# A transformer block: RWKV mixing, attention, spatial gating and gated feed-forward

A Trainium2 kernel in Tile, and a series of changes to it. Each change is traced through the code, then its result is given.

The kernel normalises 512 tokens, runs dense projections, the RWKV chain, attention and spatial gating on them, then the output projection and a gated feed-forward layer. Each weight unit is loaded into `wf`, split into `wh` and `wl`, and multiplied in three float32r products, while ACT, DVE and GpSimd do the rest. `tc.manual_schedule` leaves PE in code order, and `Order` interleaves generators into that order by a modelled clock `od.t` and named signals. PSUM's eight banks are shared by tag: `acc`, `rb` and `sb` have two buffers each, `yb` and `ob` one. Data dependencies and slot releases are tracked by the framework, so a tile's first write waits until a slot of its tag is free.

## The inputs

The reference program's inputs, by name, type and shape:

~~~text
x: float32 [1, 512, 1024]
pre_mix_g: float32 [1, 1024]
w_in: float32 [1, 1024, 3072]
rwkv_mu: float32 [1, 1408]
rwkv_w0: float32 [1, 384]
rwkv_w2: float32 [1, 64, 384]
rwkv_a0: float32 [1, 384]
rwkv_a2: float32 [1, 64, 384]
rwkv_g2: float32 [1, 128, 384]
rwkv_k_k: float32 [1, 384]
rwkv_k_a: float32 [1, 384]
rwkv_r_k: float32 [1, 6, 64]
rwkv_lnx_g: float32 [1, 384]
rwkv_lnx_b: float32 [1, 384]
gmlp_ln_g: float32 [1, 256]
gmlp_ln_b: float32 [1, 256]
gmlp_w_s: float32 [1, 4, 128, 128]
gmlp_b_s: float32 [1, 4, 128]
w_out: float32 [1, 1024, 1024]
post_mix_g: float32 [1, 1024]
pre_ffn_g: float32 [1, 1024]
w_ffn_in: float32 [1, 1024, 5632]
w_ffn_out: float32 [1, 2816, 1024]
post_ffn_g: float32 [1, 1024]
~~~

## The kernel

This version passes the check below. Parts that the changes do not touch are left out, as marked.

~~~python
import math
from contextlib import ExitStack
import concourse.bass as bass
import concourse.tile as tile
from concourse import mybir
from concourse._compat import with_exitstack
F32 = mybir.dt.float32
F32R = mybir.dt.float32r
BF = mybir.dt.bfloat16
AF = mybir.ActivationFunctionType
OP = mybir.AluOpType
AX = mybir.AxisListType
S = 512
D = 1024
KB = D // 128
NB = S // 128
HD = 64
DR = 384
NP = 3
CH = 64
NC = S // CH
FF = 2816
FB = FF // 128
A_COLS = 1408
T_INV = 29000.0
T_TURN = 9500.0
L_R, L_A, L_X = 1100.0, 1200.0, 1200.0
Q0, K0, V0 = 1408, 1792, 2176
U0, G0 = 2560, 2816
NEG = -1.0e30
PRI_W = 20000
PRI_R = 4000
C1 = -0.5 * math.exp(-0.5)
GELU_C = math.sqrt(2.0 / math.pi)
class Order:
    def __init__(self, tc):
        self.tc, self.t, self.side, self.events = tc, 0.0, [], {}
    def spend(self, cols, dt):
        self.t += max(0.42 * cols, 107.0) if dt == F32R else 0.84 * cols if dt == F32 else 0.42 * cols
    def signal(self, name, after=0.0):
        self.events[name] = self.t + after
    def add(self, gen, rank, high=0):
        self.side.append([rank, len(self.side), 0.0, gen, high])
        self.side.sort(key=lambda s: s[:2])
    def when(self, s):
        return self.events.get(s[2], math.inf) if isinstance(s[2], str) else s[2]
    def step(self, s):
        with self.tc.high_priority(offset=s[4]):
            try:
                r = next(s[3])
                s[2] = r if isinstance(r, str) else self.t + r
            except StopIteration:
                self.side.remove(s)
    def pump(self):
        while True:
            s = next((s for s in self.side if self.when(s) <= self.t), None)
            if s is None:
                return
            self.step(s)
    def until(self, name=None):
        self.pump()
        while self.side if name is None else name not in self.events:
            s = min(self.side, key=self.when)
            assert self.when(s) < math.inf, (name, [x[2] for x in self.side])
            self.t = max(self.t, self.when(s))
            self.pump()
        if name is not None:
            self.t = max(self.t, self.events[name])
            self.pump()
@with_exitstack
def block_kernel(ctx: ExitStack, tc: tile.TileContext, x, pre_mix_g, w_in, rwkv_mu, rwkv_w0, rwkv_w2,
# ... lines 72 to 77 left out
    class pe:
        @staticmethod
        def matmul(out_, lhsT, rhs, **kw):
            n = 1
            for e in rhs.shape[1:]:
                n *= e
            od.spend(n, rhs.dtype)
            return nc.tensor.matmul(out_, lhsT, rhs, **kw)
        @staticmethod
        def transpose(out_, in_, idn):
            od.spend(in_.shape[0], F32)
            return nc.tensor.transpose(out_, in_, idn)
    ctx.enter_context(tc.manual_schedule(engines={mybir.EngineType.PE}))
    const = ctx.enter_context(tc.tile_pool(name="const", bufs=1))
    wpool = ctx.enter_context(tc.tile_pool(name="wpool", bufs=2))
    ps = ctx.enter_context(tc.tile_pool(name="ps", bufs=1, space=bass.MemoryType.PSUM))
    def bank(name, bufs):
        return ps.tile([128, 512], F32, name=name, bufs=bufs)
    def acc():
        return bank("acc", 2)
    def rb():
        return bank("rb", 2)
    def yb():
        return bank("yb", 1)
    def sb():
        return bank("sb", 2)
    def ob():
        return bank("ob", 1)
    x_rows = x[0].rearrange("(t p) d -> p t d", p=128)
    out_rows = out[0].rearrange("(t p) d -> p t d", p=128)
    def ct(shape, name, dt=F32):
        return const.tile(shape, dt, name=name)
    def brow(ap, n, parts=128):
        return bass.AP(tensor=ap.tensor, offset=ap.offset, ap=[[0, parts], [1, n]])
    def w_load(src, ks, c0, nc_):
        n = (ks.stop - ks.start + (ks.step or 1) - 1) // (ks.step or 1) * nc_
        t = wpool.tile([128, 1024], F32, name="wf")[:, :n]
        sp.dma_start(t.rearrange("p (k c) -> p k c", c=nc_),
                     src.rearrange("(k p) c -> p k c", p=128)[:, ks, c0:c0 + nc_])
        return t
    wspool = ctx.enter_context(tc.tile_pool(name="wsplit", bufs=2))
    class Feed:
        def __init__(self, specs, pools=(wspool,), on_pool=(), halve=False):
            self.specs, self.pools, self.on_pool, self.halve = specs, pools, on_pool, halve
            self.pos, self.ready = 0, []
        def load(self):
            i = self.pos
            self.pos += 1
            return i, w_load(*self.specs[i])
        def split(self, it):
            i, t = it
            sp_ = self.pools[i % len(self.pools)]
            h = sp_.tile([128, 1024], F32R, name="wh")[:, :t.shape[1]]
            l = sp_.tile([128, 1024], F32R, name="wl")[:, :t.shape[1]]
            n = t.shape[1]
            eng = pool if i in self.on_pool else dve
            cuts = [slice(0, n)] if not self.halve else [slice(0, n // 2), slice(n // 2, n)]
            for c in cuts:
                act.activation(h[:, c], t[:, c], AF.Copy)
# ... lines 137 to 139 left out
        def next(self):
            with tc.high_priority(offset=PRI_W):
                if not self.ready:
                    self.split(self.load())
                return self.ready.pop(0)
    def fm_cols(c0):
        return (w_in[0], slice(0, 8), c0, 128)
    A_ORDER = [9, 3, 0, 4, 1, 5, 2, 6, 7, 8]
    specs = [fm_cols(128 * j) for j in A_ORDER]
    specs += [(w_in[0], slice(2 * i, 2 * i + 2), V0, DR) for i in range(4)]
    specs += [fm_cols(Q0), fm_cols(K0), fm_cols(1280), fm_cols(Q0 + 128), fm_cols(K0 + 128),
              (w_in[0], slice(0, 4), G0, 256), (w_in[0], slice(4, 8), G0, 256), fm_cols(Q0 + 256), fm_cols(K0 + 256),
              fm_cols(U0), fm_cols(U0 + 128)]
    feed = Feed(specs, on_pool=[1, 3, 5, 7, 9] + list(range(10, len(specs))), halve=True)
    NPR = 32
    prow = ct([NPR, 128], "prow")
    grow0 = ct([KB, 128], "grow0")
    act.dma_start(grow0, pre_mix_g[0].rearrange("(r c) -> r c", c=128))
    def rows_in(r0, ap, n):
        sp.dma_start(prow[r0:r0 + n, :], ap.rearrange("(r c) -> r c", c=128))
    ident = ct([128, 128], "ident")
    pool.memset(ident, 1.0)
    pool.affine_select(out=ident, in_=ident, pattern=[[1, 128]], compare_op=OP.is_equal, fill=0.0,
                       base=0, channel_multiplier=-1)
    mhalf = ct([128, 32], "mhalf")
    pool.memset(mhalf, -0.5)
    h1 = const.tile([128, KB, S], F32R, name="bigh")
    l1 = const.tile([128, KB, S], F32R, name="bigl")
    ss = ct([128, 4], "ss")
    rs = ct([128, 4], "rs")
    cols = ct([128, NPR], "cols")
    gcol = ct([128, KB], "gcol")
    p0 = ExitStack()
    p0p = p0.enter_context(tc.tile_pool(name="p0", bufs=1))
    xt = p0p.tile([128, NB, D], F32, name="xt")
    junk = p0p.tile([128, D], BF, name="junk")
    with tc.high_priority(offset=2 * PRI_W):
        for t in range(2):
            sp.dma_start(xt[:, t, :], x_rows[:, t, :])
        first = [feed.load() for _ in range(2)]
        for t in range(2, NB):
            sp.dma_start(xt[:, t, :], x_rows[:, t, :])
        rows_in(0, rwkv_mu[0], 11)
# ... lines 183 to 191 left out
        dve.tensor_copy(gcol, pc)
        def norm_x(th):
            for t in range(2 * th, 2 * th + 2):
                act.activation(junk, xt[:, t, :], AF.Square, scale=1.0 / 32, accum_out=ss[:, t:t + 1])
                dve.tensor_scalar(rs[:, t:t + 1], ss[:, t:t + 1], 1e-6, None, op0=OP.add)
                pool.tensor_tensor(rs[:, t:t + 1], rs[:, t:t + 1], mhalf[:, 0:1], op=OP.pow)
                dve.tensor_scalar(xt[:, t, :], xt[:, t, :], rs[:, t:t + 1], None, op0=OP.mult)
        def turn_x(th):
            tk = slice(256 * th, 256 * th + 256)
            for k in range(KB):
                pt = (rb if k % 2 else sb)()[:, :256]
                for t in range(2):
                    pe.transpose(pt[:, t * 128:(t + 1) * 128], xt[:, 2 * th + t, k * 128:(k + 1) * 128], ident)
                act.activation(h1[:, k, tk], pt, AF.Copy, scale=gcol[:, k:k + 1])
                dve.scalar_tensor_tensor(l1[:, k, tk], pt, gcol[:, k:k + 1], h1[:, k, tk].bitcast(F32),
                                         op0=OP.mult, op1=OP.subtract)
                yield 250.0
# ... lines 209 to 214 left out
    def second_half():
        yield 3000.0
        yield from turn_x(1)
        pc = ob()[:, :32]
        pe.transpose(pc, prow, ident[:32, :32])
        dve.tensor_copy(cols, pc)
        od.signal("x")
# ... lines 222 to 240 left out
    keep = ph1.enter_context(tc.tile_pool(name="keep", bufs=1))
    def kt(shape, name, dt=F32):
        return keep.tile(shape, dt, name=name)
# ... lines 244 to 290 left out
    att = ph1.enter_context(tc.tile_pool(name="att", bufs=1))
    ar = keep.tile([128, NP, NC, 2, CH], F32, name="ar")
    bkt = keep.tile([128, NP * NC, 128], F32, name="bkt")
    p4 = keep.tile([128, NP * NC, 2, 2, CH], F32, name="p4")
    sv = keep.tile([128, NP, NC, 2, CH], F32, name="sv")
    bb = keep.tile([128, NP, S], F32, name="bb")
    sg = keep.tile([128, S], F32, name="sg")
    pcc = keep.tile([128, NP, NC], F32, name="pcc")
    qT = att.tile([128, 3, S], F32, name="qT")
    kT = att.tile([128, 3, S], F32, name="kT")
    u2 = att.tile([128, 2, S], F32, name="u2")
    vt = att.tile([128, NB, DR], F32, name="vt")
    vg = att.tile([128, NB, 256], F32, name="vg")
    wst = att.tile([128, 4, 128], F32, name="wst")
    wsr = att.tile([128, 4, 128], F32, name="gt")
    act.dma_start(wsr, gmlp_w_s[0].rearrange("g t s -> t g s"))
    bsb = att.tile([128, 2, 128], F32, name="bsb")
    for g in range(4):
        act.dma_start(bsb[64 * (g % 2):64 * (g % 2) + 64, g // 2, :], brow(gmlp_b_s[0, g], 128, 64))
    lng = att.tile([128, 256], F32, name="lng")
    lnb = att.tile([128, 256], F32, name="lnb")
# ... lines 312 to 314 left out
    RT = [qT[:, p, :] for p in range(NP)]
    KT = [vt.rearrange("p t c -> p (t c)")[:, S * p:S * p + S] for p in range(NP)]
    VT = [kT[:, p, :] for p in range(NP)]
    RKT = [u2[:, 0, :], u2[:, 1, :], vg[:, 0:2, :].rearrange("p t c -> p (t c)")]
    prep = ExitStack()
    pr = prep.enter_context(tc.tile_pool(name="prep", bufs=1))
    wdad = pr.tile([128, S], F32, name="wdad")
    eps_ = [pr.tile([128, NC, CH + 1], F32, name="ep%d" % i) for i in range(2)]
    for e in eps_:
        pool.memset(e[:, :, 0:1], 1.0)
    def dense_fm():
        wh, wl = feed.next()
        wh = wh.rearrange("p (k c) -> p k c", k=KB)
        wl = wl.rearrange("p (k c) -> p k c", k=KB)
        p = acc()
        for k in range(KB):
            pe.matmul(p, wh[:, k], h1[:, k], start=(k == 0), stop=False)
            pe.matmul(p, wh[:, k], l1[:, k], start=False, stop=False)
            pe.matmul(p, wl[:, k], h1[:, k], start=False, stop=(k == KB - 1))
            if k < KB - 1:
                od.pump()
        return p
    def dense_tm(units, n, per, banks):
        ps_ = [f() for f in banks]
        nk = KB // units
        for i in range(units):
            wh, wl = feed.next()
            wh = wh.rearrange("p (k c) -> p k c", k=nk)
            wl = wl.rearrange("p (k c) -> p k c", k=nk)
            for t in range(NB):
                tk = slice(128 * t, 128 * t + 128)
                p = ps_[t // per][:, n * (t % per):n * (t % per) + n]
                for kk in range(nk):
                    k = nk * i + kk
                    pe.matmul(p, h1[:, k, tk], wh[:, kk], start=(k == 0 and t % per == 0), stop=False,
                              skip_group_check=True)
                    pe.matmul(p, h1[:, k, tk], wl[:, kk], start=False, stop=False, skip_group_check=True)
                    pe.matmul(p, l1[:, k, tk], wh[:, kk], start=False, stop=(k == KB - 1), skip_group_check=True)
                    if i < units - 1 or t < NB - 1 or kk < nk - 1:
                        od.pump()
        return ps_
    def shift(p, j, dst):
        act.activation(dst, p, AF.Copy, scale=omu[:, j:j + 1])
        dve.scalar_tensor_tensor(dst[:, 1:], p[:, :S - 1], cols[:, MU + j:MU + j + 1], dst[:, 1:],
                                 op0=OP.mult, op1=OP.add)
    def v3(t):
        return t.rearrange("p (c s) -> p c s", c=NC)
    def pt2(name, bufs=2):
        return pr.tile([128, S], F32, name=name, bufs=bufs)
    HR = [slice(0, 64), slice(64, 128)]
    ens, tas, k2s, rxs = {}, {}, {}, {}
    def decay(p):
        pc_ = slice(128 * p, 128 * p + 128)
        ep = eps_[p % 2]
        pz = sb()
        pe.matmul(pz, lora[0:64, pc_], wdad[0:64, :], start=True, stop=True)
        pa = sb()
        pe.matmul(pa, lora[64:128, pc_], wdad[64:128, :], start=True, stop=True)
        ld = pt2("ld", 1)
        act.activation(ld, pz, AF.Tanh, bias=half[:, p:p + 1], scale=0.5)
        tas[p] = ta = pt2("ta")
        act.activation(ta, pa, AF.Tanh, bias=half[:, 3 + p:4 + p], scale=0.5)
        dve.tensor_scalar(ld, ld, C1, C1, op0=OP.mult, op1=OP.add)
        lc = pt2("lc", 1)
        dve.tensor_tensor_scan(lc, cmask.rearrange("p c s -> p (c s)"), ld, 0.0, op0=OP.mult, op1=OP.add)
        act.activation(ep[:, :, 1:], v3(lc), AF.Exp)
        ens[p] = en = pt2("en")
        act.activation(en, lc, AF.Exp, scale=-1.0)
        pool.tensor_scalar(pcc[:, p, :], ep[:, :, CH], 1.0, 0.0, op0=OP.mult, op1=OP.add)
    def norms():
        yield "wdad"
        for p in range(NP):
            if p == 2:
                yield "pairs0"
            decay(p)
            yield "k%d" % p
            k = KT[p]
            sq = pt2("sq")
            act.activation(sq, k, AF.Square, scale=cols[:, KK + p:KK + p + 1])
            yield 900.0
            pn = ob()
            for t in range(NB):
                pe.matmul(pn[:, 2 * t:2 * t + 2], sq[:, 128 * t:128 * t + 128], hsel, start=True, stop=True)
            rn = pr.tile([128, 8], F32, name="rn", bufs=2)
            dve.tensor_scalar(rn, pn[:, 0:8], 1e-24, None, op0=OP.max)
            pool.tensor_tensor(rn, rn, mhalf[:, 0:8], op=OP.pow)
            rxs[p] = rx = pt2("rx")
            act.copy(rx.rearrange("p (a i) -> p a i", a=8), rn.unsqueeze(2).to_broadcast([128, 8, 64]))
            k2s[p] = k2 = pt2("k2")
            dve.tensor_scalar(k2, tas[p], kah[:, p:p + 1], kao[:, p:p + 1], op0=OP.mult, op1=OP.add)
            dve.tensor_tensor(k2, k2, k, op=OP.mult)
            od.signal("norm%d" % p, 3300.0)
            yield 0.0
    def products():
        for p in range(NP):
            yield "norm%d" % p
            pr_ = ob()
            for t in range(NB):
                pe.transpose(pr_[:, 128 * t:128 * t + 128], rxs[p][:, 128 * t:128 * t + 128], ident)
            ta, ep, en, k2 = tas[p], eps_[p % 2], ens[p], k2s[p]
            kn = pt2("kn", 1)
            dve.scalar_tensor_tensor(kn, KT[p], cols[:, KK + p:KK + p + 1], pr_, op0=OP.mult, op1=OP.mult)
            dve.scalar_tensor_tensor(ar[:, p, :, 0, :], v3(kn), -1.0, ep[:, :, 0:CH], op0=OP.mult, op1=OP.mult)
            dve.scalar_tensor_tensor(kn, kn, 0.5, en, op0=OP.mult, op1=OP.mult)
            bk = pr.tile([128, NC, 2, CH], F32, name="bk", bufs=2)
            for h in range(2):
                q = HR[h]
                pool.tensor_tensor(bk[q, :, 1 - h, :], v3(k2[q]), v3(en[q]), op=OP.mult)
                dve.scalar_tensor_tensor(bk[q, :, h, :], v3(ta[q]), 1.0, v3(kn[q]), op0=OP.add, op1=OP.mult)
            yield 4000.0
            yield "r%d" % p
            r = RT[p]
            dve.tensor_tensor(ar[:, p, :, 1, :], v3(r), ep[:, :, 1:], op=OP.mult)
            for cg in range(2):
                yield 1200.0
                pp = [rb(), rb()]
                for c in range(4):
                    for h in range(2):
                        pe.matmul(pp[h][:, 128 * c:128 * c + 128], bk[HR[h], 4 * cg + c].rearrange("p a s -> p (a s)"),
                                  ar[HR[h], p, 4 * cg + c].rearrange("p a s -> p (a s)"), start=True, stop=True)
                for h in range(2):
                    u = NC * p + 4 * cg
                    dve.tensor_tensor(p4[:, u:u + 4, h].rearrange("p c a s -> p c (a s)"),
                                      pp[h].rearrange("p (c a) -> p c a", c=4),
                                      pmask.rearrange("p a s -> p (a s)").unsqueeze(1).to_broadcast([128, 4, 128]),
                                      op=OP.mult)
            dve.tensor_tensor(bk.rearrange("p c a s -> p c (a s)"), bk.rearrange("p c a s -> p c (a s)"),
                              ep[:, :, CH:CH + 1].to_broadcast([128, NC, 128]), op=OP.mult)
            dve.scalar_tensor_tensor(RKT[p], r, cols[:, RK + p:RK + p + 1], k2, op0=OP.mult, op1=OP.mult)
            yield 2800.0
            for cg in range(2):
                pt = yb()
                for c in range(4):
                    pe.transpose(pt[:, 128 * c:128 * c + 128], bk[:, 4 * cg + c].rearrange("p a s -> p (a s)"), ident)
                u = NC * p + 4 * cg
                act.activation(bkt[:, u:u + 4, :].rearrange("p c m -> p (c m)"), pt, AF.Copy)
                yield 900.0
            od.signal("pairs%d" % p)
    def values():
        for p in range(NP):
            yield "v%d" % p
            yield "pairs%d" % p
            v = VT[p]
            pv = yb()
            for t in range(NB):
                pe.matmul(pv[:, 128 * t:128 * t + 128], v[:, 128 * t:128 * t + 128], cbd, start=True, stop=True)
            pv4 = pv.rearrange("p (t h i) -> p t h i", t=NB, h=2)
            for e in range(2):
                for h in range(2):
                    act.activation(sv[HR[1 - h], p, e::2, h, :], pv4[HR[e], :, h, :], AF.Copy)
            yield 1600.0
            pb = yb()
            pe.matmul(pb, onesbd, RKT[p], start=True, stop=True)
            dve.tensor_tensor(bb[:, p, :], pb, v, op=OP.mult)
            yield 1200.0
        od.signal("values")
    sol = ExitStack()
    st_ = {}
    def inverse():
        yield "pairs2"
        prep.close()
        so = sol.enter_context(tc.tile_pool(name="sol", bufs=1))
        st_["tt"] = tt = so.tile([128, NP * NC, CH], F32, name="tt")
        st_["rn"] = so.tile([128, 24], F32, name="rn2")
        st_["y"] = so.tile([128, NP, S], F32, name="y")
        ca = so.tile([128, 32, 32], F32, name="ca")
        ma = so.tile([128, 32, 32], F32, name="ma")
        ta = so.tile([128, 32, 32], F32, name="tinv")
        tmp = so.tile([128, 1024], F32, name="tmp")
        st_["at2"] = sol.enter_context(tc.tile_pool(name="att2", bufs=1))
        st_["rsb"] = [ma.rearrange("p a b -> p (a b)")[:, 192 * i:192 * i + 192].rearrange("p (a b) -> p a b", a=NP)
                      for i in range(4)]
        st_["sq"] = ta.rearrange("p a b -> p (a b)")[:, 0:768].rearrange("p (a b) -> p a b", a=NP)
        st_["rx"] = tmp[:, 0:768].rearrange("p (a b) -> p a b", a=NP)
        od.signal("sol")
        pool.memset(ca[:, NP * NC:, :], 0.0)
        for h in range(2):
            for b in range(2):
                q = slice(64 * h + 32 * b, 64 * h + 32 * b + 32)
                (act.copy if b else dve.tensor_copy)(ca[q, :NP * NC, :], p4[q, :, h, 0, 32 * b:32 * b + 32])
        dve.transpose(ma, ca.rearrange("p u t -> p t u"))
        pool.memset(tt, 0.0)
# ... lines 497 to 508 left out
        for h in range(2):
            for b in range(2):
                q = slice(64 * h + 32 * b, 64 * h + 32 * b + 32)
                (act.copy if b else dve.tensor_copy)(tt[q, :, 32 * b:32 * b + 32], tc_[q, :NP * NC, :])
        yield T_INV
        xo = tmp[:, :768].rearrange("p (u s) -> p u s", s=32)
# ... lines 515 to 552 left out
    def chain():
        yield "values"
        tt, y = st_["tt"], st_["y"]
        for c in range(NC):
# ... lines 557 to 600 left out
            yield t0 + L_X - od.t
    def rwkv_out(th):
        yield "y%d" % th
        y, sq, rx = st_["y"], st_["sq"], st_["rx"]
# ... lines 605 to 636 left out
    def rwkv():
        yield from products()
        yield from inverse()
        yield from chain()
    pos = {}
    def head(pair, hh):
# ... lines 643 to 649 left out
        for qb in range(NB):
# ... lines 651 to 654 left out
            mx = att.tile([128, 4], F32, name="mx%d" % hh, bufs=2)
            dve.tensor_reduce(mx[:, 0:1], s[:, :n], axis=AX.X, op=OP.max)
            dve.tensor_scalar(mx[:, 1:2], mx[:, 0:1], -0.125, None, op0=OP.mult)
            e = st_["at2"].tile([128, S], F32, name="ee%d" % hh, bufs=2)
# ... lines 659 to 665 left out
            pts = st_["at2"].tile([128, NB, 128], F32, name="pts%d" % hh)
# ... lines 667 to 676 left out
    def attention(pair):
        yield "head%d" % (2 * pair)
        yield "head%d" % (2 * pair + 1)
        act.copy(qT[:, pair, :], pos[pair])
        od.signal("att%d" % pair)
        yield "dense"
        to_mix(3 + pair, qT[:, pair, :])
        od.signal("mix%d" % (3 + pair))
    def to_mix(kb, src):
        act.copy(mh[:, kb, :], src)
        dve.tensor_tensor(ml[:, kb, :], src, mh[:, kb, :].bitcast(F32), op=OP.subtract)
    zg = kT
    gt = att.tile([128, S], F32, name="gt", bufs=1)
    def gelu2(p, dst, t1):
        act.activation(t1, p, AF.Square)
        dve.tensor_scalar(t1, t1, 0.044715, 1.0, op0=OP.mult, op1=OP.add)
        dve.tensor_tensor(t1, t1, p, op=OP.mult)
        act.activation(t1, t1, AF.Tanh, scale=GELU_C)
        dve.scalar_tensor_tensor(dst, t1, 1.0, p, op0=OP.add, op1=OP.mult)
    def gmlp_norm():
        st = att.tile([128, 8], F32, name="st")
        for t in range(NB):
            act.activation(gt[:, 0:256], vg[:, t, :], AF.Copy, accum_out=st[:, t:t + 1])
            dve.tensor_scalar(st[:, t:t + 1], st[:, t:t + 1], 1.0 / 256, None, op0=OP.mult)
            dve.tensor_scalar(vg[:, t, :], vg[:, t, :], st[:, t:t + 1], None, op0=OP.subtract)
            act.activation(gt[:, 0:256], vg[:, t, :], AF.Square, scale=1.0 / 16, accum_out=st[:, 4 + t:5 + t])
        dve.tensor_scalar(st[:, 4:8], st[:, 4:8], 4e-6, None, op0=OP.add)
        pool.tensor_tensor(st[:, 4:8], st[:, 4:8], mhalf[:, 0:4], op=OP.pow)
        for t in range(NB):
            dve.scalar_tensor_tensor(vg[:, t, :], vg[:, t, :], st[:, 4 + t:5 + t], lng, op0=OP.mult, op1=OP.mult)
        dve.tensor_tensor(vg, vg, lnb.unsqueeze(1).to_broadcast([128, NB, 256]), op=OP.add)
    def gmlp():
        yield "vg"
        yield "att1"
        for gp in range(2):
# ... lines 712 to 717 left out
            dve.tensor_tensor(zg[:, gp, :].rearrange("p (t c) -> p t c", t=NB), pg.rearrange("p (t c) -> p t c", t=NB),
                              bsb[:, gp, :].unsqueeze(1).to_broadcast([128, NB, 128]), op=OP.add)
            yield 300.0
        for gp in range(2):
# ... lines 722 to 724 left out
        for gp in range(2):
            to_mix(6 + gp, u2[:, gp, :])
        od.signal("mix6")
    def block_a(p, j):
        if j == 9:
            shift(p, 9, wdad)
            act.activation(wdad[0:64, :], wdad[0:64, :], AF.Tanh)
            od.signal("wdad", 2300.0)
        else:
            pi, w = j % 3, j // 3
            shift(p, j, (RT, KT, VT)[w][pi])
            od.signal("rkv"[w] + str(pi), 1700.0)
        od.pump()
    od.add(rwkv(), 0, PRI_R)
    od.add(norms(), 1, PRI_R)
    od.add(values(), 2, PRI_R)
    for th in range(2):
        od.add(rwkv_out(th), 3, PRI_R)
    for b in range(3):
        for hh in range(2):
# ... lines 745 to 747 left out
    for i, j in enumerate(A_ORDER):
        block_a(two.pop(0) if two else dense_fm(), j)
        if i == 4:
            pw = ob()
            for g in range(4):
                pe.transpose(pw[:, 128 * g:128 * g + 128], wsr[:, g, :], ident)
            dve.tensor_tensor(wst, pw.rearrange("p (g t) -> p g t", g=4),
                              tri.unsqueeze(1).to_broadcast([128, 4, 128]), op=OP.mult)
    od.until("pairs2")
    for t, p in enumerate(dense_tm(4, DR, 1, (acc, acc, sb, sb))):
        act.copy(vt[:, t, :], p[:, :DR])
    od.signal("vt", 1500.0)
    def dense_qk(b):
        for dst in (qT, kT):
            p = dense_fm()
            act.copy(dst[:, b, :], p)
            od.pump()
        od.signal("qk%d" % b, 800.0)
    od.until("values")
    dense_qk(0)
    p = dense_fm()
    shift(p, 10, sg)
    act.activation(sg, sg, AF.Tanh, scale=0.5)
    dve.tensor_scalar(sg, sg, 0.5, 0.5, op0=OP.mult, op1=OP.add)
    od.signal("sg", 2500.0)
    dense_qk(1)
    for t, p in enumerate(dense_tm(2, 256, 2, (acc, acc))):
        gelu2(p, vg[:, 2 * t:2 * t + 2, :].rearrange("p t c -> p (t c)"), gt)
    gmlp_norm()
    od.signal("vg", 18000.0)
    dense_qk(2)
    for b in range(2):
        p = dense_fm()
        gelu2(p, u2[:, b, :], gt)
        od.signal("u%d" % b, 4000.0)
        od.pump()
    od.signal("dense")
    od.until()
    sol.close()
    ph1.close()
    ph2 = ExitStack()
    res = ph2.enter_context(tc.tile_pool(name="res", bufs=1))
    wsp2 = ph2.enter_context(tc.tile_pool(name="wsplit2", bufs=2))
    wpools = (wspool, wsp2)
    x2 = res.tile([128, NB, D], F32, name="x2")
    for t in range(NB):
        sp.dma_start(x2[:, t, :], x_rows[:, t, :])
    grow = res.tile([128, D], F32, name="grow")
    act.dma_start(grow, brow(post_mix_g[0], D))
    frow = res.tile([128, D], F32, name="frow")
    act.dma_start(frow, brow(pre_ffn_g[0], D))
    h2 = res.tile([128, KB, S], F32R, name="h2")
    l2 = res.tile([128, KB, S], F32R, name="l2")
    sm = res.tile([128, 8], F32, name="sm")
    raw = res.tile([128, NB, 512], F32, name="raw")
    def tm_gemm(specs, ah, al, units, fin, by_token, flip=0):
        for hf in range(2):
            pa = [f() for f in ((rb, rb, yb, ob) if hf ^ flip else (acc, acc, sb, sb))]
            ws = {}
            nun = len(units)
            tail = by_token if hf else 0
            seq = []
            for ui in range(nun - tail):
                for t in range(NB):
                    seq.append((ui, t))
            for t in range(NB):
                for ui in range(nun - tail, nun):
                    seq.append((ui, t))
            for ui, t in seq:
                if ui not in ws:
                    wh, wl = specs.next()
                    ws[ui] = (wh.rearrange("p (k c) -> p k c", k=2), wl.rearrange("p (k c) -> p k c", k=2))
                wh, wl = ws[ui]
                tk = slice(128 * t, 128 * t + 128)
                for i in range(2):
                    k = units[ui][i]
                    first, last = ui == 0 and i == 0, ui == nun - 1 and i == 1
                    pe.matmul(pa[t], ah[k][:, tk], wh[:, i], start=first, stop=False)
                    pe.matmul(pa[t], ah[k][:, tk], wl[:, i], start=False, stop=False)
                    pe.matmul(pa[t], al[k][:, tk], wh[:, i], start=False, stop=last)
                    od.pump()
                if ui == nun - 1:
                    fin(hf, t, pa[t])
    def pair_slice(k):
        return slice(k[0], k[1] + 1, k[1] - k[0])
    o_units = [(3, 4), (0, 5), (1, 2), (6, 7)]
    ofeed = Feed([(w_out[0], pair_slice(k), 512 * hf, 512) for hf in range(2) for k in o_units], wpools)
    def epilogue(gr, after):
        def fin(hf, t, p):
            cs = slice(512 * hf, 512 * hf + 512)
            junk = res.tile([128, 512], BF, name="junk2")
            act.activation(junk, p, AF.Square, scale=1.0 / 32, accum_out=sm[:, 2 * t + hf:2 * t + hf + 1])
            y = raw[:, t, :] if hf == 0 else res.tile([128, 512], F32, name="etmp", bufs=2)
            dve.tensor_tensor(y, p, gr[:, cs], op=OP.mult)
            if hf == 0:
                return
            dve.scalar_tensor_tensor(rs[:, t:t + 1], sm[:, 2 * t:2 * t + 1], 1e-6, sm[:, 2 * t + 1:2 * t + 2],
                                     op0=OP.add, op1=OP.add)
            pool.tensor_tensor(rs[:, t:t + 1], rs[:, t:t + 1], mhalf[:, 0:1], op=OP.pow)
            for i, src in ((0, raw[:, t, :]), (1, y)):
                cs = slice(512 * i, 512 * i + 512)
                dve.scalar_tensor_tensor(x2[:, t, cs], src, rs[:, t:t + 1], x2[:, t, cs], op0=OP.mult, op1=OP.add)
                after(t, i)
        return fin
    def to_ffn(t, hf):
        if hf:
            od.add(turn(t), t, PRI_R)
    def turn(t):
        xs = res.tile([128, D], F32, name="xs", bufs=2)
        act.activation(raw[:, t, :].bitcast(BF), x2[:, t, :], AF.Square, scale=1.0 / 32, accum_out=ss[:, t:t + 1])
        dve.tensor_scalar(ss[:, t:t + 1], ss[:, t:t + 1], 1e-6, None, op0=OP.add)
        pool.tensor_tensor(ss[:, t:t + 1], ss[:, t:t + 1], mhalf[:, 0:1], op=OP.pow)
        dve.scalar_tensor_tensor(xs, x2[:, t, :], ss[:, t:t + 1], frow, op0=OP.mult, op1=OP.mult)
        tk = slice(128 * t, 128 * t + 128)
        yield T_TURN
        for i in range(2):
            pt = rb()
            for k in range(4):
                pe.transpose(pt[:, 128 * k:128 * k + 128], xs[:, 512 * i + 128 * k:512 * i + 128 * k + 128], ident)
            p3 = pt.rearrange("p (k c) -> p k c", k=4)
            act.copy(h2[:, 4 * i:4 * i + 4, tk], p3)
            dve.tensor_tensor(l2[:, 4 * i:4 * i + 4, tk], p3, h2[:, 4 * i:4 * i + 4, tk].bitcast(F32), op=OP.subtract)
            yield 0.0
        od.signal("h2_%d" % t, 1300.0)
    tm_gemm(ofeed, [mh[:, k] for k in range(KB)], [ml[:, k] for k in range(KB)], o_units, epilogue(grow, to_ffn), 4)
    FM = FB - KB
    fhm = res.tile([128, FM, S], F32R, name="fhm")
    flm = res.tile([128, FM, S], F32R, name="flm")
    fh = [fhm[:, i] if i < FM else mh[:, i - FM] for i in range(FB)]
    fl = [flm[:, i] if i < FM else ml[:, i - FM] for i in range(FB)]
    ffeed = Feed([(w_ffn_in[0], slice(0, 8), c + 128 * b, 128) for b in range(FB) for c in (0, FF)], wpools, on_pool=range(4))
    def gate(b, pg):
        f = res.tile([128, S], F32, name="etmp", bufs=2)
        act.activation(f, pg[0], AF.Silu)
        dve.tensor_tensor(f, f, pg[1], op=OP.mult)
        act.copy(fh[b], f)
        dve.tensor_tensor(fl[b], f, fh[b].bitcast(F32), op=OP.subtract)
    def ffn_mm(p, wh, wl, tk):
        for k in range(KB):
            pe.matmul(p[:, tk], wh[:, k], h2[:, k, tk], start=(k == 0), stop=False)
            pe.matmul(p[:, tk], wh[:, k], l2[:, k, tk], start=False, stop=False)
            pe.matmul(p[:, tk], wl[:, k], h2[:, k, tk], start=False, stop=(k == KB - 1))
            od.pump()
    def ffn_w():
        return tuple(w.rearrange("p (k c) -> p k c", k=KB) for w in ffeed.next())
    ws = [ffn_w() for _ in range(4)]
    pf = [acc(), acc(), sb(), sb()]
    for th in range(2):
        od.until("h2_%d" % (2 * th + 1))
        for p, w in zip(pf, ws):
            ffn_mm(p, *w, slice(256 * th, 256 * th + 256))
    gate(0, pf[0:2])
    gate(1, pf[2:4])
    for b in range(2, FB):
        pg = []
        for i in range(2):
            p = (sb if b % 2 else acc)()
            ffn_mm(p, *ffn_w(), slice(0, S))
            pg.append(p)
        gate(b, pg)
    f_units = [(k, k + 1) for k in range(0, FB, 2)]
    orow = res.tile([128, D], F32, name="grow")
    act.dma_start(orow, brow(post_ffn_g[0], D))
    wfeed = Feed([(w_ffn_out[0], pair_slice(k), 512 * hf, 512) for hf in range(2) for k in f_units], wpools)
    def store(t, hf):
        cs = slice(512 * hf, 512 * hf + 512)
        sp.dma_start(out_rows[:, t, cs], x2[:, t, cs])
    tm_gemm(wfeed, fh, fl, f_units, epilogue(orow, store), 3, 1)
    ph2.close()
_INS = ['x', 'pre_mix_g', 'w_in', 'rwkv_mu', 'rwkv_w0', 'rwkv_w2', 'rwkv_a0', 'rwkv_a2', 'rwkv_g2', 'rwkv_k_k',
        'rwkv_k_a', 'rwkv_r_k', 'rwkv_lnx_g', 'rwkv_lnx_b', 'gmlp_ln_g', 'gmlp_ln_b', 'gmlp_w_s', 'gmlp_b_s', 'w_out',
        'post_mix_g', 'pre_ffn_g', 'w_ffn_in', 'w_ffn_out', 'post_ffn_g']
_OUTS = [((1, 512, 1024), 'float32')]
def kernel(**inputs):
# ... lines 922 to 928 left out
    for name in _INS:
        a = _np.ascontiguousarray(inputs[name])
        arrays[f"in_{name}_dram"] = a
        args.append(nc.dram_tensor(f"in_{name}_dram", a.shape, _mybir.dt.from_np(a.dtype), kind="ExternalInput").ap())
    for i, (shape, dtype) in enumerate(_OUTS):
        dt = _mybir.dt.from_np(_np.dtype(dtype))
        args.append(nc.dram_tensor(f"out_{i}_dram", shape, dt, kind="ExternalOutput").ap())
    with _tile.TileContext(nc, schedule_with_timeline_sim=True) as tc:
        block_kernel(tc, *args)
    r = _run(nc, [arrays], core_ids=[0])
    return r.results[0]["out_0_dram"]
~~~

## The check

Each version is built for the chip and then run in the instruction-level simulator with its race detector on. The run must end, and the outputs must be finite and agree with the reference within bounds. A version can fail by a data race (a PSUM bank conflict among them), a semaphore race, a deadlock, NaN or inf, wrong values, a read of memory that it has not written, or a refusal by the build. The simulator fills memory that was never written with NaN and refuses most reads of bytes that still belong to an earlier tile. Tile gives a tile its slot at its first write; tiles of one tag take their slots in the order in which the code first writes them, while other ready work may be reordered; a deadlock over slots is found when the kernel is built.

## Change 1, to the kernel above

~~~diff
--- before.py
+++ after.py
@@ -800,12 +800,12 @@
     l2 = res.tile([128, KB, S], F32R, name="l2")
     sm = res.tile([128, 8], F32, name="sm")
     raw = res.tile([128, NB, 512], F32, name="raw")
-    def tm_gemm(specs, ah, al, units, fin, by_token, flip=0):
+    def tm_gemm(specs, ah, al, units, fin, last, flip=0):
         for hf in range(2):
-            pa = [f() for f in ((rb, rb, yb, ob) if hf ^ flip else (acc, acc, sb, sb))]
+            pa = [f() for f in ((rb, rb, rb, ob) if hf ^ flip else (acc, acc, sb, sb))]
             ws = {}
             nun = len(units)
-            tail = by_token if hf else 0
+            tail = last if hf else 0
             seq = []
             for ui in range(nun - tail):
                 for t in range(NB):
~~~

The change renames the `by_token` parameter of `tm_gemm` to `last` and takes the third accumulator of the `rb` half from `rb` in place of `yb`. Two things are to be checked: whether the value of `last` read by `tail` gives a `seq` that the accumulators' slots allow in each half, and whether every `rb` tile in `pa` can get a slot before PE must write it.

`last` enters the first `tm_gemm` call as 4, but the loop body runs `first, last = ui == 0 and i == 0, ui == nun - 1 and i == 1`, which rebinds the parameter. The half `hf` = 0 ends on unit 3 with `i` = 1, so it leaves `last` as `True`, and in `hf` = 1 `tail` counts 1. `seq` then visits units 0 to 2 across all four tokens and unit 3 across all four. All four accumulators are open at once.

In that half `pa` comes from `(rb, rb, rb, ob)`, and `bank("rb", 2)` has two slots. PE keeps code order. Tokens 0 and 1 of unit 0 take both slots, and the first matmul of token 2 needs a third. `pa[0]` is released after `fin(1, 0, pa[0])` has read it, which needs the unit 3 matmuls of token 0. Those stand behind the waiting matmul on PE, so neither side moves.

The second call, with `flip` 1, opens three `rb` tiles in its unit-ordered `hf` = 0 as well, but it lies later on PE.

Verdict: it deadlocks.

Result: the version deadlocked.

~~~text
DeadlockException: Deadlock detected!
Tile grow_4623 (needed by I-4624, InstDMACopy from kernel.py::910) is waiting for a slot of tag 'grow' (without tag= or offset=, a tile's tag is its name) of pool 'res' (bufs=1); all of that tag's slots are held by grow_2675.
Tile rb_2821 (needed by I-2841, InstMatmult from kernel.py::85) is waiting for a slot of tag 'rb' (without tag= or offset=, a tile's tag is its name) of pool 'ps' (bufs=2); all of that tag's slots are held by rb_2819, rb_2820.
Tile wh_2994 (needed by I-2996, InstActivation from kernel.py::136) is waiting for a slot of tag 'wh' (without tag= or offset=, a tile's tag is its name) of pool 'wsplit' (bufs=2); all of that tag's slots are held by wh_2825, wh_2885.
[cut]
~~~

## Change 2, to the kernel above

~~~diff
--- before.py
+++ after.py
@@ -802,7 +802,7 @@
     raw = res.tile([128, NB, 512], F32, name="raw")
     def tm_gemm(specs, ah, al, units, fin, by_token, flip=0):
         for hf in range(2):
-            pa = [f() for f in ((rb, rb, yb, ob) if hf ^ flip else (acc, acc, sb, sb))]
+            pa = [f() for f in ((rb, yb, ob, sb) if hf ^ flip else (acc, acc, sb, sb))]
             ws = {}
             nun = len(units)
             tail = by_token if hf else 0
@@ -835,8 +835,7 @@
     def epilogue(gr, after):
         def fin(hf, t, p):
             cs = slice(512 * hf, 512 * hf + 512)
-            junk = res.tile([128, 512], BF, name="junk2")
-            act.activation(junk, p, AF.Square, scale=1.0 / 32, accum_out=sm[:, 2 * t + hf:2 * t + hf + 1])
+            act.activation(wdad[:, 256:512].bitcast(BF), p, AF.Square, scale=1.0 / 32, accum_out=sm[:, 2 * t + hf:2 * t + hf + 1])
             y = raw[:, t, :] if hf == 0 else res.tile([128, 512], F32, name="etmp", bufs=2)
             dve.tensor_tensor(y, p, gr[:, cs], op=OP.mult)
             if hf == 0:
@@ -852,22 +851,30 @@
     def to_ffn(t, hf):
         if hf:
             od.add(turn(t), t, PRI_R)
+            od.signal("fin%d" % t)
     def turn(t):
+        if t > 1:
+            yield "turned%d" % (t - 2)
+        act.activation(raw[:, t, :].bitcast(BF), x2[:, t, :], AF.Square, scale=1.0 / 32, accum_out=ss[:, t:t + 1])
         xs = res.tile([128, D], F32, name="xs", bufs=2)
-        act.activation(raw[:, t, :].bitcast(BF), x2[:, t, :], AF.Square, scale=1.0 / 32, accum_out=ss[:, t:t + 1])
-        dve.tensor_scalar(ss[:, t:t + 1], ss[:, t:t + 1], 1e-6, None, op0=OP.add)
+        dve.tensor_tensor(xs, x2[:, t, :], frow, op=OP.mult)
+        pool.tensor_scalar(ss[:, t:t + 1], ss[:, t:t + 1], 1.0, 1e-6, op0=OP.mult, op1=OP.add)
         pool.tensor_tensor(ss[:, t:t + 1], ss[:, t:t + 1], mhalf[:, 0:1], op=OP.pow)
-        dve.scalar_tensor_tensor(xs, x2[:, t, :], ss[:, t:t + 1], frow, op0=OP.mult, op1=OP.mult)
+        dg = wdad[:, 128 * (t % 2):128 * (t % 2) + 128]
+        dve.tensor_scalar(dg, ident, ss[:, t:t + 1], None, op0=OP.mult)
         tk = slice(128 * t, 128 * t + 128)
         yield T_TURN
+        yield "fin%d" % min(t + 1, NB - 1)
         for i in range(2):
-            pt = rb()
+            pt = (yb if i else rb)()
             for k in range(4):
-                pe.transpose(pt[:, 128 * k:128 * k + 128], xs[:, 512 * i + 128 * k:512 * i + 128 * k + 128], ident)
+                pe.matmul(pt[:, 128 * k:128 * k + 128], xs[:, 512 * i + 128 * k:512 * i + 128 * k + 128], dg,
+                          start=True, stop=True)
             p3 = pt.rearrange("p (k c) -> p k c", k=4)
             act.copy(h2[:, 4 * i:4 * i + 4, tk], p3)
             dve.tensor_tensor(l2[:, 4 * i:4 * i + 4, tk], p3, h2[:, 4 * i:4 * i + 4, tk].bitcast(F32), op=OP.subtract)
             yield 0.0
+        od.signal("turned%d" % t)
         od.signal("h2_%d" % t, 1300.0)
     tm_gemm(ofeed, [mh[:, k] for k in range(KB)], [ml[:, k] for k in range(KB)], o_units, epilogue(grow, to_ffn), 4)
     FM = FB - KB
~~~

The change reassigns `tm_gemm` banks, puts the `epilogue` square output and a scaled identity `dg` in `wdad`, and turns `xs` by matmul with `dg`, ordered by new signals. Two things are to be checked: whether `wdad` owns its bytes wherever `epilogue` and `turn` access it, and whether each `pt` in `turn` can get its `rb` or `yb` slot at its place in PE order.

`wdad = pr.tile([128, S], F32, name="wdad")` belongs to pool `prep`. `inverse` runs `prep.close()` and opens `sol` on the returned space, with `tt`, `y` and `ca` in it. A tile is released after all its accessors, and these now include the `epilogue` square into `wdad[:, 256:512]` and the `dg` matmuls of `turn`. The first writes of `sol`, such as `pool.memset(tt, 0.0)`, wait for that release.

The epilogue needs `tm_gemm`, and `od.until()` places all work of `inverse`, `chain` and `rwkv_out` on `tt` and `y` before it on PE. So `sol` waits for `wdad`, `wdad` for the epilogue, and the epilogue for work on `sol`. Dense matmuls behind that work never run: their units keep both `wh` slots of `wsplit`, the next `split` waits, and its own load and the one behind it fill both `wf` slots.

In `turn`, `yield "fin%d" % min(t + 1, NB - 1)` puts every `pt` after `fin` of tokens 0 and 1, whose accumulators are the `rb` and `yb` ones. That place holds, but is never reached.

Verdict: it deadlocks.

Result: the version deadlocked.

~~~text
DeadlockException: Deadlock detected!
Tile wh_1696 (needed by I-1698, InstActivation from kernel.py::136) is waiting for a slot of tag 'wh' (without tag= or offset=, a tile's tag is its name) of pool 'wsplit' (bufs=2); all of that tag's slots are held by wh_1272, wh_1482.
Tile wf_2112 (needed by I-2113, InstDMACopy from kernel.py::115) is waiting for a slot of tag 'wf' (without tag= or offset=, a tile's tag is its name) of pool 'wpool' (bufs=2); all of that tag's slots are held by wf_1694, wf_1813.
If the tiles on a line above must be live at the same time, raise bufs= for their tag or give some of them another tag.
  line 943, in kernel: with _tile.TileContext(nc, schedule_with_timeline_sim=True) as tc:
~~~

## Change 3, to the kernel above

~~~diff
--- before.py
+++ after.py
@@ -800,12 +800,12 @@
     l2 = res.tile([128, KB, S], F32R, name="l2")
     sm = res.tile([128, 8], F32, name="sm")
     raw = res.tile([128, NB, 512], F32, name="raw")
-    def tm_gemm(specs, ah, al, units, fin, by_token, flip=0):
+    def tm_gemm(specs, ah, al, units, fin, last, flip=0):
         for hf in range(2):
             pa = [f() for f in ((rb, rb, yb, ob) if hf ^ flip else (acc, acc, sb, sb))]
             ws = {}
             nun = len(units)
-            tail = by_token if hf else 0
+            tail = last if hf else 0
             seq = []
             for ui in range(nun - tail):
                 for t in range(NB):
@@ -853,8 +853,8 @@
         if hf:
             od.add(turn(t), t, PRI_R)
     def turn(t):
-        xs = res.tile([128, D], F32, name="xs", bufs=2)
-        act.activation(raw[:, t, :].bitcast(BF), x2[:, t, :], AF.Square, scale=1.0 / 32, accum_out=ss[:, t:t + 1])
+        xs = res.tile([128, D], F32, name="xs")
+        act.activation(xs, x2[:, t, :], AF.Square, scale=1.0 / 32, accum_out=ss[:, t:t + 1])
         dve.tensor_scalar(ss[:, t:t + 1], ss[:, t:t + 1], 1e-6, None, op0=OP.add)
         pool.tensor_tensor(ss[:, t:t + 1], ss[:, t:t + 1], mhalf[:, 0:1], op=OP.pow)
         dve.scalar_tensor_tensor(xs, x2[:, t, :], ss[:, t:t + 1], frow, op0=OP.mult, op1=OP.mult)
~~~

The change renames the `by_token` parameter of `tm_gemm` to `last`, gives `xs` one buffer, and writes the square in `turn` to `xs` in place of `raw`. Two things are to be checked: whether the value of `last` read by `tail` yields a `seq` that completes every accumulator correctly, and whether the `xs` slot can pass from each `turn` to the next without a circular wait.

The loop's `first, last = ...` rebinds the parameter, and the final pair of `hf` = 0 leaves it `True`, so in `hf` = 1 `tail` counts 1. `range(nun - tail)` gives units 0 to 2 of four, or 0 to 9 of eleven, and the second loop adds the last unit once per token. Every `(ui, t)` occurs once, unit 0 carries `start` and the last unit `stop`. The four open accumulators take two `rb`, one `yb` and one `ob`, or two `acc` and two `sb`, which is what those tags hold.

After token 0's `fin`, 18 matmuls of about 215 ns remain, below `T_TURN`, so the transposes follow the last accumulator on PE and `fin` frees their `rb` slots.

`xs` is first written by the Square, overwritten by `scalar_tensor_tensor`, and last read by eight transposes. `od.add(turn(t), t, PRI_R)` ranks by `t` with equal delays, so one token's transposes precede the next's. The next `xs` waits for those eight, and none of them needs a later `xs`.

Verdict: it passes the check.

Result: the version passed the check.

## Change 4, on top of change 3

~~~diff
--- before.py
+++ after.py
@@ -23,7 +23,6 @@
 FB = FF // 128
 A_COLS = 1408
 T_INV = 29000.0
-T_TURN = 9500.0
 L_R, L_A, L_X = 1100.0, 1200.0, 1200.0
 Q0, K0, V0 = 1408, 1792, 2176
 U0, G0 = 2560, 2816
@@ -802,7 +801,7 @@
     raw = res.tile([128, NB, 512], F32, name="raw")
     def tm_gemm(specs, ah, al, units, fin, last, flip=0):
         for hf in range(2):
-            pa = [f() for f in ((rb, rb, yb, ob) if hf ^ flip else (acc, acc, sb, sb))]
+            pa = [f() for f in ((rb, rb, rb, ob) if hf ^ flip else (acc, acc, sb, sb))]
             ws = {}
             nun = len(units)
             tail = last if hf else 0
@@ -825,7 +824,6 @@
                     pe.matmul(pa[t], ah[k][:, tk], wh[:, i], start=first, stop=False)
                     pe.matmul(pa[t], ah[k][:, tk], wl[:, i], start=False, stop=False)
                     pe.matmul(pa[t], al[k][:, tk], wh[:, i], start=False, stop=last)
-                    od.pump()
                 if ui == nun - 1:
                     fin(hf, t, pa[t])
     def pair_slice(k):
@@ -850,25 +848,21 @@
                 after(t, i)
         return fin
     def to_ffn(t, hf):
-        if hf:
-            od.add(turn(t), t, PRI_R)
-    def turn(t):
+        if hf == 0:
+            return
         xs = res.tile([128, D], F32, name="xs")
         act.activation(xs, x2[:, t, :], AF.Square, scale=1.0 / 32, accum_out=ss[:, t:t + 1])
         dve.tensor_scalar(ss[:, t:t + 1], ss[:, t:t + 1], 1e-6, None, op0=OP.add)
         pool.tensor_tensor(ss[:, t:t + 1], ss[:, t:t + 1], mhalf[:, 0:1], op=OP.pow)
         dve.scalar_tensor_tensor(xs, x2[:, t, :], ss[:, t:t + 1], frow, op0=OP.mult, op1=OP.mult)
-        tk = slice(128 * t, 128 * t + 128)
-        yield T_TURN
         for i in range(2):
             pt = rb()
             for k in range(4):
                 pe.transpose(pt[:, 128 * k:128 * k + 128], xs[:, 512 * i + 128 * k:512 * i + 128 * k + 128], ident)
+            tk = slice(128 * t, 128 * t + 128)
             p3 = pt.rearrange("p (k c) -> p k c", k=4)
             act.copy(h2[:, 4 * i:4 * i + 4, tk], p3)
             dve.tensor_tensor(l2[:, 4 * i:4 * i + 4, tk], p3, h2[:, 4 * i:4 * i + 4, tk].bitcast(F32), op=OP.subtract)
-            yield 0.0
-        od.signal("h2_%d" % t, 1300.0)
     tm_gemm(ofeed, [mh[:, k] for k in range(KB)], [ml[:, k] for k in range(KB)], o_units, epilogue(grow, to_ffn), 4)
     FM = FB - KB
     fhm = res.tile([128, FM, S], F32R, name="fhm")
@@ -887,13 +881,11 @@
             pe.matmul(p[:, tk], wh[:, k], h2[:, k, tk], start=(k == 0), stop=False)
             pe.matmul(p[:, tk], wh[:, k], l2[:, k, tk], start=False, stop=False)
             pe.matmul(p[:, tk], wl[:, k], h2[:, k, tk], start=False, stop=(k == KB - 1))
-            od.pump()
     def ffn_w():
         return tuple(w.rearrange("p (k c) -> p k c", k=KB) for w in ffeed.next())
     ws = [ffn_w() for _ in range(4)]
     pf = [acc(), acc(), sb(), sb()]
     for th in range(2):
-        od.until("h2_%d" % (2 * th + 1))
         for p, w in zip(pf, ws):
             ffn_mm(p, *w, slice(256 * th, 256 * th + 256))
     gate(0, pf[0:2])
~~~

The change moves the body of `turn` into `to_ffn`, drops the pumps and `h2_` waits, and takes the third accumulator of the `rb` half of `tm_gemm` from `rb`. Two things are to be checked: whether each `pt` in `to_ffn` can get an `rb` slot at its place in PE order, and whether all `rb` tiles in `pa` can get slots under the `seq` that `last` produces.

`fin` runs when `ui == nun - 1`, and `to_ffn(t, 1)` inside it issues eight transposes straight after that token's last matmuls. The readers of `pa[t]` in `fin`, and `act.copy` and the subtraction that read each `pt`, need only earlier PE work. A `pt` that follows a finished `rb` accumulator can therefore take its slot. No generator is left for the removed pumps, since `od.until()` emptied `od.side`.

In the first call the loop rebinds `last` through `first, last = ...`, and `hf` = 0 leaves it `True`. For `hf` = 1 `tail` counts 1, so `seq` goes unit by unit: (0, 0), (0, 1), (0, 2), (0, 3), and so on. `pa` asks for `(rb, rb, rb, ob)` against two `rb` slots. `pa[0]` and `pa[1]` take them, and the first matmul of `pa[2]` waits. `pa[0]` is released only after `fin(1, 0, pa[0])`, behind pair (3, 0), and PE's code order puts that pair behind the waiting matmul. The circle closes there; the second call's `hf` = 0 has the same three tiles but comes later.

Verdict: it deadlocks.

Result: the version deadlocked.

~~~text
DeadlockException: Deadlock detected!
Tile grow_4623 (needed by I-4624, InstDMACopy from kernel.py::902) is waiting for a slot of tag 'grow' (without tag= or offset=, a tile's tag is its name) of pool 'res' (bufs=1); all of that tag's slots are held by grow_2675.
Tile rb_2821 (needed by I-2841, InstMatmult from kernel.py::84) is waiting for a slot of tag 'rb' (without tag= or offset=, a tile's tag is its name) of pool 'ps' (bufs=2); all of that tag's slots are held by rb_2819, rb_2820.
Tile wh_3055 (needed by I-3057, InstActivation from kernel.py::135) is waiting for a slot of tag 'wh' (without tag= or offset=, a tile's tag is its name) of pool 'wsplit' (bufs=2); all of that tag's slots are held by wh_2825, wh_2885.
[cut]
~~~

## Change 5, on top of change 3

~~~diff
--- before.py
+++ after.py
@@ -23,7 +23,6 @@
 FB = FF // 128
 A_COLS = 1408
 T_INV = 29000.0
-T_TURN = 9500.0
 L_R, L_A, L_X = 1100.0, 1200.0, 1200.0
 Q0, K0, V0 = 1408, 1792, 2176
 U0, G0 = 2560, 2816
@@ -850,25 +849,21 @@
                 after(t, i)
         return fin
     def to_ffn(t, hf):
-        if hf:
-            od.add(turn(t), t, PRI_R)
-    def turn(t):
+        if hf == 0:
+            return
         xs = res.tile([128, D], F32, name="xs")
         act.activation(xs, x2[:, t, :], AF.Square, scale=1.0 / 32, accum_out=ss[:, t:t + 1])
         dve.tensor_scalar(ss[:, t:t + 1], ss[:, t:t + 1], 1e-6, None, op0=OP.add)
         pool.tensor_tensor(ss[:, t:t + 1], ss[:, t:t + 1], mhalf[:, 0:1], op=OP.pow)
         dve.scalar_tensor_tensor(xs, x2[:, t, :], ss[:, t:t + 1], frow, op0=OP.mult, op1=OP.mult)
-        tk = slice(128 * t, 128 * t + 128)
-        yield T_TURN
         for i in range(2):
             pt = rb()
             for k in range(4):
                 pe.transpose(pt[:, 128 * k:128 * k + 128], xs[:, 512 * i + 128 * k:512 * i + 128 * k + 128], ident)
+            tk = slice(128 * t, 128 * t + 128)
             p3 = pt.rearrange("p (k c) -> p k c", k=4)
             act.copy(h2[:, 4 * i:4 * i + 4, tk], p3)
             dve.tensor_tensor(l2[:, 4 * i:4 * i + 4, tk], p3, h2[:, 4 * i:4 * i + 4, tk].bitcast(F32), op=OP.subtract)
-            yield 0.0
-        od.signal("h2_%d" % t, 1300.0)
     tm_gemm(ofeed, [mh[:, k] for k in range(KB)], [ml[:, k] for k in range(KB)], o_units, epilogue(grow, to_ffn), 4)
     FM = FB - KB
     fhm = res.tile([128, FM, S], F32R, name="fhm")
@@ -887,13 +882,11 @@
             pe.matmul(p[:, tk], wh[:, k], h2[:, k, tk], start=(k == 0), stop=False)
             pe.matmul(p[:, tk], wh[:, k], l2[:, k, tk], start=False, stop=False)
             pe.matmul(p[:, tk], wl[:, k], h2[:, k, tk], start=False, stop=(k == KB - 1))
-            od.pump()
     def ffn_w():
         return tuple(w.rearrange("p (k c) -> p k c", k=KB) for w in ffeed.next())
     ws = [ffn_w() for _ in range(4)]
     pf = [acc(), acc(), sb(), sb()]
     for th in range(2):
-        od.until("h2_%d" % (2 * th + 1))
         for p, w in zip(pf, ws):
             ffn_mm(p, *w, slice(256 * th, 256 * th + 256))
     gate(0, pf[0:2])
~~~

The change moves the body of `turn` into `to_ffn`, so that the transposes follow each token's epilogue directly, and drops the `h2_` signals and waits. Two things are to be checked: whether each `pt` can get an `rb` slot at its place in PE order beside the `pa` accumulators, and whether `h2` and `l2` are fully written before `ffn_mm` reads them.

In the version it starts from, `last` is rebound to `True` by the end of `hf` = 0, so the first call's `hf` = 1 runs unit by unit with four open accumulators: two in `rb`, one in `yb`, one in `ob`. At unit 3 token 0 finishes, and `fin` reads `pa[0]` with the Square and `dve.tensor_tensor(y, p, ...)`, neither needing later PE work. That frees one `rb` slot for the first `pt`. `act.copy` and the subtraction free it again for the second `pt`, while `pa[1]` keeps the other slot. Token 1 repeats this, and `yb` and `ob` serve tokens 2 and 3. The single `xs` is free for the next token after eight transposes already ahead on PE.

Each `to_ffn(t, 1)` writes `h2` and `l2` for `k` 0 to 3 and 4 to 7 over 128 tokens, so four calls cover all 512. They are now issued inside `tm_gemm`, before the code of `ffn_mm`, with no generator left to pump. The tracked read-after-write dependency makes each `ffn_mm` matmul wait for its part; the dropped signals had put that code in order, as its place in `tm_gemm` now does.

Verdict: it passes the check.

Result: the version passed the check.

## Change 6, to the kernel above

~~~diff
--- before.py
+++ after.py
@@ -389,9 +389,9 @@
             decay(p)
             yield "k%d" % p
             k = KT[p]
-            sq = pt2("sq")
+            sq = pt2("sq", 1)
             act.activation(sq, k, AF.Square, scale=cols[:, KK + p:KK + p + 1])
-            yield 900.0
+            yield 1500.0
             pn = ob()
             for t in range(NB):
                 pe.matmul(pn[:, 2 * t:2 * t + 2], sq[:, 128 * t:128 * t + 128], hsel, start=True, stop=True)
@@ -403,7 +403,7 @@
             k2s[p] = k2 = pt2("k2")
             dve.tensor_scalar(k2, tas[p], kah[:, p:p + 1], kao[:, p:p + 1], op0=OP.mult, op1=OP.add)
             dve.tensor_tensor(k2, k2, k, op=OP.mult)
-            od.signal("norm%d" % p, 3300.0)
+            od.signal("norm%d" % p, 4500.0)
             yield 0.0
     def products():
         for p in range(NP):
@@ -427,7 +427,7 @@
             dve.tensor_tensor(ar[:, p, :, 1, :], v3(r), ep[:, :, 1:], op=OP.mult)
             for cg in range(2):
                 yield 1200.0
-                pp = [rb(), rb()]
+                pp = [rb(), sb()]
                 for c in range(4):
                     for h in range(2):
                         pe.matmul(pp[h][:, 128 * c:128 * c + 128], bk[HR[h], 4 * cg + c].rearrange("p a s -> p (a s)"),
~~~

The change gives `sq` one buffer, lengthens two delays in `norms`, and takes the second tile of `pp` in `products` from `sb` in place of `rb`. Two things are to be checked: whether `pp[1]` can get an `sb` slot in PE order beside the other `sb` users, such as `decay`, and whether each `sq` is read by its matmuls before the next takes its slot.

`sb` has two slots. `decay` fills `pz` and `pa` without a yield between, and two Tanh activations read them into `ld` and `ta`. `ld` is freed by the scan. `ta` has two buffers, and pair 2's `decay` follows `yield "pairs0"`, when pair 0's products have been issued. Neither read needs a later PE instruction. The even-`k` tiles of `turn_x` are likewise complete once issued, and the `(acc, acc, sb, sb)` banks of `dense_tm` follow `od.until("pairs2")`. At `pp = [rb(), sb()]` no unfinished accumulator sits in `sb`, so `pp[1]` gets a slot, and the `dve.tensor_tensor` into `p4` frees it for the next `cg`.

Each `sq` is written by one Square and read by four matmuls into `pn`. In `norms` those matmuls precede the next pair's Square, and the single slot passes on only after they have read. They need `sq` of their own pair and an `ob` slot, nothing from the next `sq`. The longer delays move steps in PE order, while the signals `pairs0` and `norm%d` still hold at most two pairs in the two-buffer tags.

Verdict: it passes the check.

Result: the version passed the check.
